# A change to a kernel

A Trainium2 kernel in Tile. Each change is traced through the code before it is run; then its result is given, and at the end why.

## The inputs

From the reference program:

~~~python
D_MODEL = 1024
BATCH = 1
SEQ = 1024
DEPTH = 1
N_MEM = 256
EPS = 1e-6
HEAD_DIM = 64
DIL_PATTERNS = ((128, 1), (512, 4), (2048, 16))
N_GROUPS = len(DIL_PATTERNS)
ATTN_SLOTS = 4
ATTN_HEADS = N_GROUPS * ATTN_SLOTS
ATTN_WIDTH = ATTN_HEADS * HEAD_DIM
ATTN_OUT = ATTN_SLOTS * HEAD_DIM
ROT_DIM = HEAD_DIM // 4
ROPE_THETA = 500000.0
CONV_WIDTH = 768
CONV_K = 3
MEM_HEADS = 4
MEM_HEAD_DIM = 128
MEM_WIDTH = MEM_HEADS * MEM_HEAD_DIM
N_BRANCH = 3
IN_SIZES = (ATTN_WIDTH, ATTN_WIDTH, ATTN_WIDTH, CONV_WIDTH, CONV_WIDTH, CONV_WIDTH,
            MEM_WIDTH, N_BRANCH * D_MODEL)
IN_COLS = sum(IN_SIZES)
IN_SPLITS = tuple(int(c) for c in np.cumsum(IN_SIZES)[:-1])
N_EXPERT_GROUPS = 4
EXPERTS_PER_GROUP = 8
N_EXPERTS = N_EXPERT_GROUPS * EXPERTS_PER_GROUP
TOP_K = 2
EXPERT_FF = 512
MOE_BLOCK = 256
kernel_name = 'hybrid_dilated_conv_mem_hmoe_block'
~~~

The reference program's inputs, by name, type and shape:

~~~text
x: float32 [1, 1024, 1024]
mem: float32 [1, 256, 1024]
positions: int32 [1, 1024]
g_mix: float32 [1, 1024]
g_mem: float32 [1, 1024]
w_in: float32 [1, 1024, 8192]
g_qn_attn: float32 [1, 64]
g_kn_attn: float32 [1, 64]
w_conv: float32 [1, 3, 768]
w_mem_kv: float32 [1, 1024, 1024]
g_qn_mem: float32 [1, 128]
g_kn_mem: float32 [1, 128]
w_proj_attn: float32 [1, 256, 1024]
w_proj_conv: float32 [1, 768, 1024]
w_proj_mem: float32 [1, 512, 1024]
w_out: float32 [1, 1024, 1024]
g_ffn: float32 [1, 1024]
w_router_group: float32 [1, 1024, 4]
b_router_group: float32 [1, 4]
w_router_expert: float32 [1, 1024, 32]
b_router_expert: float32 [1, 32]
w_gate: float32 [1, 32, 1024, 512]
w_up: float32 [1, 32, 1024, 512]
w_down: float32 [1, 32, 512, 1024]
~~~

## The kernel

This version passes the check below. Parts that the changes do not touch are left out, as marked.

~~~python
import math
from fractions import Fraction
from contextlib import ExitStack
import numpy as np
import concourse.bass as bass
import concourse.tile as tile
from concourse import mybir
from concourse.masks import make_identity
from concourse._compat import with_exitstack
F32 = mybir.dt.float32
F32R = mybir.dt.float32r
BF = mybir.dt.bfloat16
# ... lines 13 to 19 left out
P = 128
S = 1024
D = 1024
NT = S // P
KT = D // P
# ... lines 25 to 27 left out
HD = 64
ROT = 16
THETA = 500000.0
DILS = (1, 4, 8)
# ... lines 32 to 39 left out
class WStream:
# ... lines 41 to 52 left out
        t = self.raw.tile([P, 512], F32, name="wraw", tag="wraw")
# ... lines 54 to 60 left out
    def _split(self):
# ... lines 62 to 67 left out
        self.nc.scalar.activation(t[:, 0, :n], r, AF.Copy)
# ... lines 69 to 90 left out
class Emit:
# ... lines 92 to 94 left out
    def later(self, n, fn):
        self.q.append((self.t + n, len(self.q), fn))
    def _due(self, all_=False):
        while True:
            for k, (t, _, fn) in enumerate(self.q):
# ... lines 100 to 107 left out
    def unit(self, fn):
        while self.a and self.a[0][0] <= self.t:
            self.a.pop(0)[1]()
        fn()
        self.t += 1
        self._due()
# ... lines 114 to 120 left out
def tile_hybrid_block(ctx, tc, x, mem, positions, g_mix, g_mem, w_in, g_qn_attn, g_kn_attn,
# ... lines 122 to 132 left out
    const = ctx.enter_context(tc.tile_pool(name="const", bufs=1))
# ... lines 134 to 136 left out
    r8 = ctx.enter_context(tc.tile_pool(name="r8", bufs=6))
    m8 = ctx.enter_context(tc.tile_pool(name="m8", bufs=2))
    mm = ctx.enter_context(tc.tile_pool(name="mm", bufs=4, space=PSUM))
    tr = ctx.enter_context(tc.tile_pool(name="tr", bufs=2, space=PSUM))
# ... lines 141 to 145 left out
    E = Emit()
# ... lines 147 to 150 left out
    def bank(name="mmb"):
        return mm.tile([P, 512], F32, name=name, tag="mm")
    def trb(name="trb"):
        return tr.tile([P, 512], F32, name=name, tag="tr")
# ... lines 155 to 157 left out
        return small.tile(shape, dt, name=name, tag=name, **({"bufs": bufs} if bufs else {}))
# ... lines 159 to 183 left out
    def mm3(ps, l, r, first, last):
        (lh, ll), (rh, rl) = l, r
        nc.tensor.matmul(ps, lhsT=lh, rhs=rh, start=first, stop=False)
        nc.tensor.matmul(ps, lhsT=lh, rhs=rl, start=False, stop=False)
        nc.tensor.matmul(ps, lhsT=ll, rhs=rh, start=False, stop=last)
    def split(hi, lo, src, g=None):
        if g is None:
            nc.scalar.activation(hi, src, AF.Copy)
            nc.vector.tensor_tensor(lo, src, hi.bitcast(F32), OP.subtract)
        else:
            nc.scalar.activation(hi, src, AF.Copy, scale=g)
            nc.vector.scalar_tensor_tensor(lo, src, g, hi.bitcast(F32), op0=OP.mult, op1=OP.subtract)
    ident = const.tile([P, P], F32, name="ident")
    make_identity(nc, ident)
    gT = const.tile([P, 2, KT], F32, name="gT")
# ... lines 199 to 201 left out
    wraw = dense.enter_context(tc.tile_pool(name="wrawp", bufs=5))
# ... lines 203 to 208 left out
    def plan_qk(g):
        W["qk", g] = []
        for kt in range(KT):
# ... lines 212 to 218 left out
            gch = [blk(w_in_k, 2 * c, 2, C_GATE + b * 1024 + cb * 256, 256) for c in range(4)]
            pch = [blk(wpk, 2 * c, 2, cb * 256, 256) for c in range(nk // 2)]
            W["proj", b].append((gch, pch))
    def plan_conv():
        W["conv"] = []
        for j in range(6):
            W["conv"].append([ws.add([3, 128], [
                (0, 384, (3, 128),
                 w_in_k[:, kt, C_CONV:C_CONV + 2304].rearrange("p (s c) -> p s c", s=3)
                 [:, :, j * 128:(j + 1) * 128])]) for kt in range(KT)])
    def plan_wide(key, wk, c0):
        W[key] = [blk(wk, kt, 1, c0, 512) for kt in range(KT)]
    w_kv_k = w_mem_kv.rearrange("(k p) c -> p k c", p=P)
    def plan_v(g):
        W["v", g] = [blk(w_in_k, 2 * c, 2, C_V + g * 256, 256) for c in range(4)]
    plan_qk(0)
    plan_v(0)
    plan_v(1)
    plan_qk(1)
    plan_v(2)
    plan_wide("mk", w_kv_k, 0)
    plan_wide("mv", w_kv_k, 512)
    plan_qk(2)
    W["gate0"] = [[blk(w_in_k, 2 * c, 2, C_GATE + cb * 256, 256) for c in range(4)]
                  for cb in range(4)]
    w_pa_k = w_proj_attn.rearrange("(k p) c -> p k c", p=P)
    W["proj0"] = [blk(w_pa_k, 0, 2, cb * 256, 256) for cb in range(4)]
    plan_conv()
    plan_proj(1, w_proj_conv, 6)
    plan_wide("qm", w_in_k, C_QM)
    plan_proj(2, w_proj_mem, 4)
    w_out_k = w_out.rearrange("(k p) c -> p k c", p=P)
    for h in range(2):
        plan_wide(("out", h), w_out_k, h * 512)
    MH = 128
    msc = MH ** -0.5
    hT = [r8.tile([P, 2, S], F32R, name=f"hT{k}", tag="r8") for k in range(6)]
    hT += [m8.tile([P, 2, S], F32R, name=f"hT{k}", tag="m8") for k in range(6, 8)]
    def hcols(kt, sl):
        return hT[kt][:, 0, sl], hT[kt][:, 1, sl]
    def head_norm(pool, ps, g_tile, bufs):
# ... lines 260 to 262 left out
        nc.vector.tensor_reduce(ss, sq.rearrange("p (h d) -> p h d", d=MH), AX.X, OP.add)
        y = rsqrt(ss, 4, 1.0 / MH)
        qn = pool.tile([P, 4, MH], F32, name="mqn", tag="mqn", bufs=bufs)
        nc.vector.tensor_tensor(qn, ps.rearrange("p (h d) -> p h d", d=MH),
                                y[:, :, None].to_broadcast([P, 4, MH]), OP.mult)
        nc.gpsimd.tensor_tensor(qn, qn, g_tile[:, None, :].to_broadcast([P, 4, MH]), OP.mult)
        return qn
    xt = [a8("xt") for _ in range(4)]
    xrow = [xt[i // 2][:, i % 2] for i in range(NT)]
    for i in range(4):
        nc.sync.dma_start(xrow[i], x[i * P:(i + 1) * P])
    ws.start()
    for i in range(4, NT):
        nc.sync.dma_start(xrow[i], x[i * P:(i + 1) * P])
    xm = b8("xm")
    at = ExitStack()
    atc = at.enter_context(tc.tile_pool(name="atc", bufs=1))
# ... lines 280 to 286 stand in the diff
    def x_square(half, i):
        square(ssx_[half], i, xrow[4 * half + i])
    def x_scale(half):
        y = rsqrt(ssx_[half], 4, 1.0 / D)
        for i in range(4):
            r = xrow[4 * half + i]
            if i % 2:
                nc.scalar.activation(r, r, AF.Copy, scale=y[:, i:i + 1])
            else:
                nc.vector.tensor_scalar(r, r, y[:, i:i + 1], None, op0=OP.mult)
    def x_piece(half, kt):
        o = slice(half * 512, (half + 1) * 512)
        p = trb() if kt % 2 else smb()
        for a in range(4):
            nc.tensor.transpose(p[:, a * P:(a + 1) * P], xrow[4 * half + a][:, kt * P:(kt + 1) * P],
                                ident)
        split(hT[kt][:, 0, o], hT[kt][:, 1, o], p, gT[:, 0, kt:kt + 1])
    cs = atc.tile([P, 2, NT, 8], F32, name="cs")
    def rope_tables():
# ... lines 306 to 315 left out
        def parts(unit, bits, n):
            c, rem = [], unit
# ... lines 318 to 328 left out
        def turns(n, a, unit):
            nc.gpsimd.tensor_scalar(n, a, float(1 / unit), MAGIC, op0=OP.mult, op1=OP.add)
# ... lines 331 to 345 left out
            nc.gpsimd.tensor_tensor(ang, ang, tt, OP.add)
        for v in CA[5:]:
            less(ang, n1, v)
        wrap(ang)
        nc.gpsimd.tensor_scalar(ang, ang, 3.1415925, -3.1415925, op0=OP.min, op1=OP.max)
        def sines():
            nc.vector.tensor_scalar(tt, ang, -1.0, None, op0=OP.mult)
            nc.vector.tensor_tensor(tt, ang, tt, OP.max)
            hp = float(np.float32(math.pi / 2))
            nc.vector.tensor_scalar(tt, tt, -1.0, hp, op0=OP.mult, op1=OP.add)
            nc.vector.tensor_scalar(tt, tt, float(math.pi / 2 - hp), None, op0=OP.add)
            nc.scalar.activation(cs[:, 1], ang, AF.Sin)
            nc.scalar.activation(cs[:, 0], tt, AF.Sin)
        return sines
    og = {}
    jp = atc.tile([P, 256], F32, name="jp")
# ... lines 362 to 368 stand in the diff
    gqk = atc.tile([P, 2, HD], F32, name="gqk")
    nc.gpsimd.dma_start(gqk[:, 0], bc_rows(g_qn_attn, HD))
    nc.gpsimd.dma_start(gqk[:, 1], bc_rows(g_kn_attn, HD))
# ... lines 372 to 377 stand in the diff
        nc.vector.tensor_scalar(maskE[64:128], jp[64:128, :128], 0.0, None, op0=OP.is_le)
        nc.gpsimd.iota(par, pattern=[[1, 128]], base=128, channel_multiplier=-1)
        nc.vector.tensor_scalar(par, par, 1, None, op0=OP.bitwise_and)
        nc.vector.tensor_scalar(mask3, par, 0.0, None, op0=OP.is_equal)
        for m_ in (maskI, maskE, mask3):
            nc.vector.tensor_scalar(m_, m_, -1.0, -NEG, op0=OP.add, op1=OP.mult)
        nc.gpsimd.dma_start(gkm, bc_rows(g_kn_mem, MH))
        for kk in range(3):
            nc.gpsimd.dma_start(wc[:, :, kk], w_conv[0, kk].rearrange("(j p) -> p j", p=P))
        nc.scalar.activation(st([P, 1], "nb1", bufs=1), ident[:, 0:1], AF.Exp)
    PVLAG = (2, 2, 2)
    qT, kT, vv, statg = {}, {}, {}, {}
    def qk_chain(g, t, ps):
        dil = DILS[g]
        sq = smb("sq")
# ... lines 393 to 396 left out
        qn = atp.tile([P, 8, HD], F32, name="qn", tag="qn", bufs=3)
        nc.vector.tensor_tensor(qn, ps.rearrange("p (h d) -> p h d", d=HD),
                                y[:, :, None].to_broadcast([P, 8, HD]), OP.mult)
        qv = qn.rearrange("p (s h) d -> p s h d", s=2)
        nc.gpsimd.tensor_tensor(qv, qv, gqk[:, :, None, :].to_broadcast([P, 2, 4, HD]), OP.mult)
        rot = qn[:, :, 0:ROT].rearrange("p h (s e) -> p h s e", s=2)
        rA = atp.tile([P, 8, 2, 8], F32, name="rA", tag="rA", bufs=1)
        rB = atp.tile([P, 8, 2, 8], F32, name="rB", tag="rB", bufs=1)
# ... lines 405 to 410 left out
        def tp():
            if t == 0:
                qT[g], kT[g] = a8("qT"), a8("kT")
            p = trb()
            qf = qn.rearrange("p h d -> p (h d)")
            for c in range(4):
                nc.tensor.transpose(p[:, c * P:(c + 1) * P], qf[:, c * P:(c + 1) * P], ident)
            n = P // dil
            L = S // dil
            for c, dst in ((0, qT[g]), (1, kT[g])):
                for pr in range(2):
                    src = p[:, (2 * c + pr) * P:(2 * c + pr + 1) * P].rearrange(
                        "p (i r) -> p r i", r=dil)
                    d = dst[:, pr].rearrange("p (r i) -> p r i", r=dil)[:, :, t * n:(t + 1) * n]
                    if c == 0:
# ... lines 426 to 432 stand in the diff
            def u():
                if (g, t) == (0, 0):
                    ws.pump(2)
                    for kt in range(4):
                        x_piece(0, kt)
                        ws.pump(kt > 0)
                ps = bank()
                for kt in range(KT):
                    w = ws.get(W["qk", g][kt])
                    mm3(ps, hcols(kt, slice(t * P, (t + 1) * P)), (w[:, 0], w[:, 1]),
                        kt == 0, kt == KT - 1)
                    if t == NT - 1:
                        ws.done(W["qk", g][kt], kt % 2)
                    if (g, t) == (0, 0) and kt + 4 < KT:
                        x_piece(0, kt + 4)
                        x_square(1, kt)
                        ws.pump()
                    if g == 0 and t in (2, 3) and kt % 2:
                        x_piece(1, 4 * (t - 2) + kt // 2)
                if (g, t) == (0, 0):
                    x_scale(1)
                    sines()
                    nc.sync.dma_start(xm, mem.rearrange("(a p) d -> p a d", p=P))
                qk_chain(g, t, ps)
                ws.pump()
            return u
# ... lines 459 to 488 stand in the diff
            memT.extend([b8("memT", F32R), b8("memT", F32R)])
        p = trb()
        for b_ in range(2):
            for a in range(2):
                kt = 2 * kp + b_
                nc.tensor.transpose(p[:, (2 * b_ + a) * P:(2 * b_ + a + 1) * P],
                                    xm[:, a, kt * P:(kt + 1) * P], ident)
        for b_ in range(2):
            kt = 2 * kp + b_
            v_ = memT[kt // 4].rearrange("p s (k m) -> p s k m", k=4)
            split(v_[:, 0, kt % 4], v_[:, 1, kt % 4], p[:, b_ * 256:(b_ + 1) * 256],
                  gT[:, 1, kt:kt + 1])
        if kp == 3:
            ss = st([P, 2], "ssr2", bufs=1)
            for a in range(2):
                square(ss, a, xm[:, a])
            mrs.append(rsqrt_pool(ss, 2, 1.0 / D))
            t0s.close()
    def mem_kv(key, m_):
        def u():
            ps = bank()
            for kt in range(KT):
                w = ws.get(W[key][kt])
                v_ = memT[kt // 4].rearrange("p s (k m) -> p s k m", k=4)
                c = slice(m_ * P, (m_ + 1) * P)
                mm3(ps, (v_[:, 0, kt % 4, c], v_[:, 1, kt % 4, c]), (w[:, 0], w[:, 1]),
                    kt == 0, kt == KT - 1)
                if m_ == 1:
                    ws.done(W[key][kt], kt % 2)
            stg = atp.tile([P, 512], F32, name="stg", tag="stg", bufs=1)
            r = mrs[0][:, m_:m_ + 1]
            if key == "mv":
# ... lines 521 to 527 stand in the diff
                ss = st([P, 4], "ssm4")
                nc.vector.tensor_reduce(ss, sq, AX.X, OP.add)
                y = rsqrt_pool(ss, 4, 1.0 / MH)
                nc.gpsimd.tensor_tensor(qn, qn, y[:, :, None].to_broadcast([P, 4, MH]), OP.mult)
                nc.gpsimd.tensor_tensor(qn, qn, gkm[:, None, :].to_broadcast([P, 4, MH]), OP.mult)
                def tp():
                    stg = atp.tile([P, 512], F32, name="stg", tag="stg", bufs=1)
                    p = trb()
                    for h in range(4):
                        nc.tensor.transpose(p[:, h * P:(h + 1) * P], qn[:, h], ident)
                    nc.vector.tensor_copy(stg, p)
                    nc.gpsimd.dma_start(
                        kv_d[:, 0:D].rearrange("p (h m) -> p h m", h=4)[:, :, m_ * P:(m_ + 1) * P],
                        stg.rearrange("p (h m) -> p h m", h=4))
                E.later(6, tp)
            ws.pump()
        return u
# ... lines 545 to 548 left out
    def softmax_unit(ps, nh, nk, mask, qt, h0, g):
        pt = atp.tile([P, 512], F32, name="pt", tag="pt", bufs=4)
        sg = statg[g]
        for h in range(nh):
            c = slice(h * nk, (h + 1) * nk)
# ... lines 554 to 558 left out
        for h in range(nh):
            c = slice(h * nk, (h + 1) * nk)
# ... lines 561 to 563 left out
    def pT_of(pt):
        p = trb()
        for c in range(4):
            nc.tensor.transpose(p[:, c * P:(c + 1) * P], pt[:, c * P:(c + 1) * P], ident)
        r = atp.tile([P, 512], F32, name="pTs", tag="pTs")
        nc.scalar.activation(r, p, AF.Copy)
        return r
    def att_units(g):
        dil = DILS[g]
        L = S // dil
        units = []
        q, k = qT[g], kT[g]
        v = vv[g].rearrange("p a (t c) -> p (a t) c", c=256)
        og[g] = b8(f"og{g}")
        ov = og[g].rearrange("p a (i r) -> p a r i", r=dil)
        sel = lambda T_, h: T_[(h % 2) * 64:(h % 2 + 1) * 64, h // 2]
        def four():
            b_ = [bank(), bank()]
            return [b_[h % 2][:, (h // 2) * P:(h // 2 + 1) * P] for h in range(4)]
        def interior(r, i0, kt0, qt, pr):
            t0_ = r * L + i0
            def u():
                ps = [bank()[:, :256] for _ in range(2)]
                for h in range(2):
                    nc.tensor.matmul(ps[h],
                                     lhsT=sel(q, 2 * pr + h)[:, t0_:t0_ + P],
                                     rhs=sel(k, 2 * pr + h)[:, kt0 * P:kt0 * P + 256],
                                     start=True, stop=True)
                pt = softmax_unit(ps, 2, 256, maskI, qt, 2 * pr, g)
                def pv():
                    r_ = pT_of(pt)
                    def fin():
                        po = smb("po")
                        for h in range(2):
                            for kb in range(2):
                                c = (2 * h + kb) * P
                                nc.tensor.matmul(
                                    po[h * 64:(h + 1) * 64, :P],
                                    lhsT=v[:, kt0 + kb, (2 * pr + h) * 64:(2 * pr + h + 1) * 64],
                                    rhs=r_[:, c:c + P], start=(kb == 0), stop=(kb == 1))
                        nc.vector.tensor_copy(ov[:, pr, r, i0:i0 + P], po[:, :P])
                    E.later(1, fin)
                E.ahead(PVLAG[g], pv)
                ws.pump()
            units.append(u)
        def edge(r, kt_hi, kt_lo, qt):
            base = r * L
            def u():
                ps = four()
                for h in range(4):
                    for s, (i0, kt_) in enumerate(((L - 64, kt_hi), (0, kt_lo))):
                        nc.tensor.matmul(ps[h][s * 64:(s + 1) * 64],
                                         lhsT=sel(q, h)[:, base + i0:base + i0 + 64],
                                         rhs=sel(k, h)[:, kt_ * P:(kt_ + 1) * P],
                                         start=True, stop=True)
                pt = softmax_unit(ps, 4, P, maskE, qt, 0, g)
                def pv():
                    r_ = pT_of(pt)
                    def fin():
                        po = smb("po")
                        for h in range(4):
                            for s, kt_ in enumerate((kt_hi, kt_lo)):
                                c = (h // 2) * P + s * 64
                                nc.tensor.matmul(
                                    po[(h % 2) * 64:(h % 2 + 1) * 64, c:c + 64],
                                    lhsT=v[:, kt_, h * 64:(h + 1) * 64],
                                    rhs=r_[:, h * P + s * 64:h * P + s * 64 + 64],
                                    start=True, stop=True)
                        pv_ = po[:, :256].rearrange("p (a c) -> p a c", a=2)
                        nc.vector.tensor_copy(ov[:, :, r, L - 64:L], pv_[:, :, :64])
                        nc.vector.tensor_copy(ov[:, :, r, 0:64], pv_[:, :, 64:])
                    E.later(1, fin)
                E.ahead(PVLAG[g], pv)
                ws.pump()
            units.append(u)
        def diag(T):
            def u():
                ps = four()
                for h in range(4):
                    nc.tensor.matmul(ps[h],
                                     lhsT=sel(q, h)[:, T * P:(T + 1) * P],
                                     rhs=sel(k, h)[:, T * P:(T + 1) * P], start=True, stop=True)
                pt = softmax_unit(ps, 4, P, mask3, T, 0, g)
                def pv():
                    r_ = pT_of(pt)
                    def fin():
                        po = smb("po")
                        for h in range(4):
                            nc.tensor.matmul(
                                po[(h % 2) * 64:(h % 2 + 1) * 64, (h // 2) * P:(h // 2 + 1) * P],
                                lhsT=v[:, T, h * 64:(h + 1) * 64], rhs=r_[:, h * P:(h + 1) * P],
                                start=True, stop=True)
                        nc.vector.tensor_copy(ov[:, :, T, :],
                                              po[:, :256].rearrange("p (a i) -> p a i", a=2))
                    E.later(1, fin)
                E.ahead(PVLAG[g], pv)
                ws.pump()
# ... lines 661 to 666 left out
        elif g == 1:
# ... lines 668 to 675 left out
    def put_stats(g):
# ... lines 677 to 683 left out
        elif g == 1:
# ... lines 685 to 690 left out
    def att_group(g, before, fillers, at):
        statg[g] = st([P, NT, 2, 4], "statg", bufs=2)
        for u in qk_units(g):
            E.unit(u)
        for u in before:
            E.unit(u)
        units = att_units(g)
        for i, u in enumerate(units):
            while at and at[0] == i:
                E.unit(fillers.pop(0))
                at.pop(0)
            E.unit(u)
        for u in fillers:
            E.unit(u)
        E.later(4, lambda: put_stats(g))
# ... lines 706 to 728 left out
    def combine(ftp, ee, sel, oT1):
        fT = ftp.tile([12, S], F32, name="fT")
        for hf in range(2):
            p = trb()
            for a in range(4):
                nc.tensor.transpose(p[:12, a * P:(a + 1) * P],
                                    ee[:, hf * 4 + a].rearrange("p g h -> p (g h)"), ident)
            nc.scalar.activation(fT[:, hf * 512:(hf + 1) * 512], p[:12], AF.Copy)
        for pr in range(2):
            oT[pr] = b8("oT0", F32R) if pr == 0 else oT1
            for hf in range(2):
                def u(pr=pr, hf=hf):
                    o = slice(hf * 512, (hf + 1) * 512)
                    for g in range(3):
                        ps = bank()
                        nc.tensor.matmul(ps, lhsT=sel[:, 2 * g + pr].rearrange("p a c -> p (a c)"),
                                         rhs=fT[:, o], start=True, stop=True)
                        nc.vector.tensor_tensor(og[g][:, pr, o], og[g][:, pr, o], ps, OP.mult)
                        if g:
                            nc.gpsimd.tensor_tensor(og[0][:, pr, o], og[0][:, pr, o],
                                                    og[g][:, pr, o], OP.add)
                    split(oT[pr][:, 0, o], oT[pr][:, 1, o], og[0][:, pr, o])
                E.later(1 + 2 * pr + hf, u)
    merged = []
    def gate_steps(chunks, jj, o, last, cuts=()):
        pg = bank()
        for kt in range(KT):
            w = ws.get(chunks[kt // 2])
            c = (kt % 2) * 256 + jj * P
            mm3(pg, (w[:, 0, c:c + P], w[:, 1, c:c + P]), hcols(kt, o), kt == 0, kt == KT - 1)
# ... lines 759 to 765 left out
    def proj_mm(chunks, nk, zT, jj, o, last):
        pp = bank()
        for kt in range(nk):
            w = ws.get(chunks[kt // 2])
            c = (kt % 2) * 256 + jj * P
            mm3(pp, (w[:, 0, c:c + P], w[:, 1, c:c + P]), (zT[kt][:, 0, o], zT[kt][:, 1, o]),
# ... lines 772 to 775 left out
    halves = [(jj, hf, slice(hf * 512, (hf + 1) * 512), jj == 1 and hf == 1)
              for jj in range(2) for hf in range(2)]
    def gate0(cb, jj, hf, o, last, raw=False, cuts=()):
# ... lines 779 to 782 left out
        def end():
            pg = next(g)
            if len(merged) <= cb:
                E.flush()
                merged.append(a8("merged"))
            m_ = merged[cb][:, jj, o]
            if raw:
                nc.scalar.activation(m_, pg, AF.Copy)
                E.later(40, lambda: nc.scalar.activation(m_, m_, AF.Sigmoid))
            else:
                nc.scalar.activation(m_, pg, AF.Sigmoid)
            ws.pump()
        return [step] * len(cuts) + [end]
    def proj0(cb, jj, hf, o, last):
        def u():
            pp = proj_mm([W["proj0"][cb]], 2, oT, jj, o, last)
            m_ = merged[cb][:, jj, o]
            nc.vector.tensor_tensor(m_, pp, m_, OP.mult)
            ws.pump()
        E.unit(u)
    def project(b, nk, zT, tp_, mid=None, gates={}):
        for cb in range(4):
            gch, pch = W["proj", b][cb]
            for jj, hf, o, last in halves:
                def u(jj=jj, hf=hf, o=o, last=last, cb=cb, gch=gch, pch=pch):
                    pg = gates.pop((cb, jj, hf), None) or gate_mm(gch, jj, o, last)
                    sg = tp_.tile([P, 512], F32, name="sg", tag="sg")
                    nc.scalar.activation(sg, pg, AF.Sigmoid)
                    if mid and last and cb == 3:
                        mid()
                    pp = proj_mm(pch, nk, zT, jj, o, last)
                    m_ = merged[cb][:, jj, o]
                    nc.vector.tensor_tensor(sg, pp, sg, OP.mult)
                    nc.gpsimd.tensor_tensor(m_, m_, sg, OP.add)
                    ws.pump()
                E.unit(u)
    gate_units = [(cb,) + h for cb in range(4) for h in halves]
# ... lines 820 to 835 stand in the diff
    for u in sum(g0[4:6], []):
        E.unit(u)
    at.close()
    with tc.tile_pool(name="oT1p", bufs=1) as o1p:
        oT1 = o1p.tile([P, 2, S], F32R, name="oT1")
        with tc.tile_pool(name="ftp", bufs=1) as ftp:
            ee, sel = group_weights(ftp)
            for u in sum(g0[6:10], []):
                E.unit(u)
            combine(ftp, ee, sel, oT1)
            for u in sum(g0[10:], []):
                E.unit(u)
            assert not (E.q or E.a)
        for g_ in gate_units:
            proj0(*g_)
    with tc.tile_pool(name="zp", bufs=1) as zp:
        zT = [b8(f"zT{j}", F32R) for j in range(4)]
        zT += [zp.tile([P, 2, S], F32R, name=f"zT{j}", tag=f"zT{j}") for j in range(4, 6)]
        with tc.tile_pool(name="cvp", bufs=1) as cv:
# ... lines 855 to 857 left out
            for j in range(6):
                cxs = {}
                def cpart(s, hf, j=j):
                    ps = bank()
                    o = slice(hf * 512, (hf + 1) * 512)
                    for kt in range(KT):
                        w = ws.get(W["conv"][j][kt])
                        c = s * P
                        mm3(ps, (w[:, 0, c:c + P], w[:, 1, c:c + P]), hcols(kt, o),
                            kt == 0, kt == KT - 1)
                        if s == 1 and hf == 1:
                            ws.done(W["conv"][j][kt])
                    if s == 0:
                        cxs[hf] = cv.tile([P, 512], F32, name="cx", tag="cx", bufs=2)
                        nc.scalar.activation(cxs[hf], ps, AF.Copy)
                    elif s == 2:
                        nc.vector.tensor_tensor(up[:, 1 + hf * 512:1 + (hf + 1) * 512], ps, cxs[hf],
                                                OP.mult)
                    else:
                        y = cv.tile([P, 512], F32, name="yc", tag="cx", bufs=2)
                        nc.scalar.activation(y, up[:, hf * 512:hf * 512 + 512], AF.Copy,
# ... lines 879 to 886 left out
                for s in (0, 2, 1):
                    for hf in range(2):
                        E.unit(lambda s=s, hf=hf: cpart(s, hf))
        with tc.tile_pool(name="pjc", bufs=2) as pj:
# ... lines 891 to 899 left out
    gqm = mp.tile([P, MH], F32, name="gqm")
    nc.gpsimd.dma_start(gqm, bc_rows(g_qn_mem, MH))
# ... lines 902 to 905 left out
    def mem_q(t):
        ps = bank()
        for kt in range(KT):
            w = ws.get(W["qm"][kt])
            mm3(ps, hcols(kt, slice(t * P, (t + 1) * P)), (w[:, 0], w[:, 1]), kt == 0, kt == KT - 1)
# ... lines 911 to 916 left out
    def mem_qT(t):
        qn = mq.pop(t)
        p = trb()
        for h in range(4):
            nc.tensor.transpose(p[:, h * P:(h + 1) * P], qn[:, h], ident)
        qm = mpt.tile([P, 4, P], F32, name="qm", tag="qm", bufs=1)
        nc.scalar.activation(qm, p.rearrange("p (h m) -> p h m", h=4), AF.Copy)
        return qm
    def mem_s(t, qm):
        sps, nbs = [], []
        for hp in range(2):
            ps = bank()
# ... lines 929 to 936 left out
        def softmax():
            dns = []
            for hp in range(2):
                pt = mpt.tile([P, 512], F32, name="mpP", tag="mpP", bufs=4)
                dn = st([P, 2], "mdn")
                for h in range(2):
                    c = slice(h * 256, (h + 1) * 256)
# ... lines 944 to 947 left out
            for hp in range(2):
                nc.vector.reciprocal(dns[hp], dns[hp])
                pv_ = mP[t, hp].rearrange("p (h m) -> p h m", h=2)
                nc.gpsimd.tensor_tensor(pv_, pv_, dns[hp][:, :, None].to_broadcast([P, 2, 256]),
                                        OP.mult)
        return softmax
    def mem_pT(t, hp):
        pt = mP.pop((t, hp))
        p = trb()
        for c in range(4):
            nc.tensor.transpose(p[:, c * P:(c + 1) * P], pt[:, c * P:(c + 1) * P], ident)
        r_ = mpt.tile([P, 512], F32, name="mPT", tag="mPT", bufs=1)
        nc.scalar.activation(r_, p, AF.Copy)
        return r_
    def mem_pv(t, hp, r_):
        tok = slice(t * P, (t + 1) * P)
# ... lines 964 to 975 left out
        jj, hf, o, last = halves[i]
# ... lines 977 to 980 left out
    for t in range(NT + 3):
        def u(t=t):
            q = mem_q(t) if t < NT else mem_fill(t - NT)
            a, b = t - 2, t - 3
            next(q)
            qm = mem_qT(a) if 0 <= a < NT else None
            if carry:
                mem_pv(*carry.pop())
            if t == NT + 2:
                r_ = mem_pT(b, 0)
            next(q)
            soft = mem_s(a, qm) if qm is not None else None
            next(q)
            if 0 <= b and t < NT + 2:
                r_ = mem_pT(b, 0)
            if soft:
                soft()
            next(q)
            if b >= 0:
                mem_pv(b, 0, r_)
                carry.append((b, 1, mem_pT(b, 1)))
            for _ in q:
                pass
            if t < NT:
                mq[t] = head_norm(mpt, mq[t], gqm, 2)
            ws.pump()
        E.unit(u)
    mem_pv(*carry.pop())
    mps.close()
    def msplit(t):
        m_ = m8.tile([P, 2, KT, P], F32R, name="mt", tag="m8")
        for cb in range(4):
            c = slice(2 * cb, 2 * cb + 2)
            split(m_[:, 0, c], m_[:, 1, c], merged[cb][:, :, t * P:(t + 1) * P])
        return m_
# ... lines 1016 to 1019 left out
    iob = post.tile([P, P], BF, name="iob")
    iot = post.tile([P, NE], F32, name="iot")
    tri = post.tile([P, P], BF, name="tri")
    ones = post.tile([P, P], BF, name="ones")
    pcol = post.tile([P, 1], F32, name="pcol")
    aux = post.tile([P, NT, 9], BF, name="aux")
    base = post.tile([P, 9], BF, name="base")
# ... lines 1027 to 1038 left out
    wr = op_.tile([P, KT, 36], F32, name="wr")
    gfT = op_.tile([P, KT], F32, name="gfT")
# ... lines 1041 to 1048 left out
    def router_consts():
        nc.gpsimd.tensor_tensor(wr, wr, gfT[:, :, None].to_broadcast([P, KT, 36]), OP.mult)
# ... lines 1051 to 1053 left out
        for t_ in xe:
            nc.gpsimd.memset(t_, 0.0)
# ... lines 1056 to 1066 left out
    E.later(4, router_loads)
    E.later(6, router_consts)
# ... lines 1069 to 1072 left out
    class XStream:
# ... lines 1074 to 1106 left out
        def split(self, eng=None):
# ... lines 1108 to 1110 left out
            nc.scalar.activation(t[:, 0], src, AF.Copy)
# ... lines 1112 to 1149 left out
    class Routing:
        def __init__(self, pool):
# ... lines 1152 to 1156 left out
            self.M = T("Mh", [P, 2, NT, NE], BF)
# ... lines 1158 to 1200 left out
        def rest(self):
# ... lines 1202 to 1230 left out
            for k in range(3):
                part = aux[:, :, 3 + 2 * k:5 + 2 * k].rearrange("p t c -> p c t")
                nc.vector.tensor_copy(part, r)
                if k < 2:
                    nc.vector.tensor_tensor(r, r, part, OP.subtract)
    RT = {}
    def slot_rows(pool, e, engs):
        RT[e] = []
        for i in range(NT):
            R = pool.tile([P, CAP], BF, name="R", tag="R", bufs=8)
# ... lines 1241 to 1250 left out
    def slots(e, weights=True, rows=True):
# ... lines 1252 to 1254 left out
        for i, R in enumerate(RT.pop(e)):
            nc.tensor.matmul(v[:, o:n], lhsT=R, rhs=aux[:, i, o:n], start=False, stop=(i == NT - 1))
        es = slice(e, e + 1)
# ... lines 1258 to 1277 left out
    def scale_rows(t, y):
        h2 = H2.pop(t)
        nc.scalar.activation(h2, h2, AF.Copy, scale=y)
        nc.scalar.dma_start(hbuf[t * P:(t + 1) * P], h2)
    H2 = {}
    def tail(t, hf):
        xr = x1[t // 2][:, t % 2]
        o = slice(hf * 512, (hf + 1) * 512)
# ... lines 1286 to 1288 left out
        if hf == 1:
# ... lines 1290 to 1292 left out
            elif t == NT - 2:
# ... lines 1294 to 1307 left out
        def tp():
            if (hf, t) == (1, NT - 1):
                xT = last[:, 1, 0:512]
            else:
                xT = op_.tile([P, 512], F32, name="x1T", tag="x1T")
            p = trb()
            for a in range(4):
                nc.tensor.transpose(p[:, a * P:(a + 1) * P],
                                    xr[:, hf * 512 + a * P:hf * 512 + (a + 1) * P], ident)
            nc.scalar.activation(xT, p, AF.Copy)
            def lgt():
                ps = smb("lgp")
                for a in range(4):
                    nc.tensor.matmul(ps[:, :36], lhsT=xT[:, a * P:(a + 1) * P],
                                     rhs=wr[:, 4 * hf + a], start=(a == 0), stop=(a == 3))
                if hf == 0:
                    nc.vector.tensor_copy(lg[:, t], ps[:, :36])
                else:
                    nc.vector.tensor_tensor(lg[:, t], ps[:, :36], lg[:, t], OP.add)
            return lgt
        return norm, tp
    route = Routing(post)
    late = {}
    for hf in range(2):
        for t in range(NT):
            def u(t=t, hf=hf):
# ... lines 1334 to 1336 left out
                m_ = mts.pop((hf, t))
                ps = bank()
                for kt in range(KT):
                    w = ws.get(W["out", hf][kt])
                    mm3(ps, (m_[:, 0, kt], m_[:, 1, kt]), (w[:, 0], w[:, 1]),
                        kt == 0, kt == KT - 1)
                    if t == NT - 1:
                        ws.done(W["out", hf][kt])
                    if kt == 2 and "tp" in late:
                        late["lgt"] = late.pop("tp")()
# ... lines 1347 to 1357 left out
                norm, late["tp"] = tail(t, hf)
# ... lines 1359 to 1362 left out
                elif hf == 1 and t == 7:
                    late["norm"] = norm
                elif hf == 1 and t % 2:
# ... lines 1366 to 1370 left out
            E.unit(u)
    E.flush()
# ... lines 1373 to 1377 left out
    lgt = late["tp"]()
# ... lines 1379 to 1385 left out
    slots(0, weights=False)
    gather(0)
    slot_rows(moe, 1, (nc.vector,))
    slots(1, weights=False)
    gather(1)
    slot_rows(moe, 2, (nc.vector,))
    slots(2, weights=False)
# ... lines 1393 to 1397 left out
    def xeT(e):
        v = xe[e % 2][:CAP].rearrange("p (c a) -> p a c", a=KT)
        t = m8.tile([P, 2, KT, CAP], F32R, name="xT", tag="m8")
        for q in range(2):
            p = trb()[:, :4 * CAP]
            for a in range(4):
                nc.tensor.transpose(p[:, a * CAP:(a + 1) * CAP], v[:, 4 * q + a], ident[:CAP, :CAP])
# ... lines 1405 to 1407 left out
    def proj_e(k, e, mid=None):
        ps = bank()[:CAP]
        t = XT[e]
        for a in range(KT):
# ... lines 1412 to 1415 left out
            c = slice((a % 2) * 512, (a % 2 + 1) * 512)
            mm3(ps, (t[:, 0, a], t[:, 1, a]), (w[:, 0, c], w[:, 1, c]), a == 0, a == KT - 1)
# ... lines 1418 to 1421 left out
        ps = proj_e(0, e, (lambda: actT_e(e - 1)) if e else None)
# ... lines 1423 to 1425 left out
        ps = proj_e(1, e)
# ... lines 1427 to 1429 left out
    def actT_e(e):
        v = ACT_.pop(e).rearrange("p (c a) -> p a c", a=4)
        p = trb()[:, :4 * CAP]
        for a in range(4):
            nc.tensor.transpose(p[:, a * CAP:(a + 1) * CAP], v[:, a], ident[:CAP, :CAP])
        t = moe.tile([P, 4, CAP], F32, name="aT", tag="aT")
        nc.scalar.activation(t, p.rearrange("p (a c) -> p a c", a=4), AF.Copy)
        AT[e] = t
    def down_e(e):
        t = AT.pop(e)
        ps = [bank()[:CAP], bank()[:CAP]]
# ... lines 1441 to 1449 left out
        for h in range(2):
            nc.scalar.activation(y[:, h * 512:(h + 1) * 512], ps[h], AF.Copy,
# ... lines 1452 to 1463 left out
        slots(e, rows=False)
# ... lines 1465 to 1472 left out
    for e in range(NE):
# ... lines 1474 to 1478 left out
        elif e:
# ... lines 1480 to 1487 left out
        elif e == 1:
            late_weights(2, 4)
        elif e == 2:
# ... lines 1491 to 1495 left out
    def overflow():
        ov = ExitStack()
        op_ = ov.enter_context(tc.tile_pool(name="ovf", bufs=1))
        T = lambda name, sh, dt=F32: op_.tile(sh, dt, name=name)
# ... lines 1500 to 1502 left out
        for k_ in (1, 2, 4, 8, 16):
            nc.vector.tensor_copy(cu2, cum)
            nc.vector.tensor_tensor(cum[:, k_:], cu2[:, k_:], cu2[:, :NE - k_], OP.add)
# ... lines 1506 to 1515 left out
        with tc.For_i(0, n_ovf, 1):
# ... lines 1517 to 1535 left out
            for i in range(NT):
                R = op_.tile([P, P], BF, name="o_R", tag="o_R", bufs=2)
# ... lines 1538 to 1563 left out
            xT = T("o_xT", [P, KT, P])
            v = xo.rearrange("p (c a) -> p a c", a=KT)
            for q in range(2):
                p = trb()
                for a in range(4):
                    nc.tensor.transpose(p[:, a * P:(a + 1) * P], v[:, 4 * q + a], ident)
# ... lines 1570 to 1578 left out
            for src in (g_r, u_r):
                ps = bank()
# ... lines 1581 to 1589 left out
            p = trb()
            av = gs.rearrange("p (c a) -> p a c", a=4)
            for a in range(4):
                nc.tensor.transpose(p[:, a * P:(a + 1) * P], av[:, a], ident)
            aT = T("o_aT", [P, 4, P])
            nc.vector.tensor_copy(aT, p.rearrange("p (a c) -> p a c", a=4))
            py = [bank(), bank()]
# ... lines 1597 to 1603 left out
            for c in range(2):
                o = slice(c * 512, (c + 1) * 512)
# ... lines 1606 to 1618 left out
def kernel(**inputs):
# ... lines 1620 to 1629 left out
    for i, (shape, dtype) in enumerate(_OUTS):
# ... lines 1631 to 1636 left out
~~~

## The check

Each version is built for the chip and then run in the instruction-level simulator with its race detector on. The run must end, and the outputs must be finite and agree with the reference within bounds. A version can fail by a data race, a semaphore race, a deadlock, NaN or inf, wrong values, a read of memory that it has not written, or a refusal by the build. The simulator fills memory that was never written with NaN and refuses most reads of bytes that still belong to an earlier tile. Tile gives a tile its slot at its first write; tiles of one tag take their slots in the order in which the code first writes them, while other ready work may be reordered; a deadlock over slots is found when the kernel is built. The race detector takes semaphore waits and drains, with what follows from them, as order. Queue order serves between TensorE's matmuls and transposes, except in the row-tile case below; on another engine it does not order a compute instruction's write after an earlier compute instruction's read, whatever the distance. It also counts as data races, when nothing orders them, two engines on one PSUM bank and 32-partition quadrant, reads included; two matmuls from different row tiles of one tiling mode into one bank and quadrant; and two Pool instructions in which different Q7 cores both read or both write the same 16 partitions, the cores being counted from each operand's start partition. A wait on an engine's compute instruction covers its earlier compute instructions. Most reads of SBUF or PSUM bytes last written under another tensor's name are refused, padding included.

## Change 1, to the kernel above

~~~diff
--- before.py
+++ after.py
@@ -280,7 +280,8 @@
     atp = at.enter_context(tc.tile_pool(name="atp", bufs=2))
     t0s = ExitStack()
     t0 = t0s.enter_context(tc.tile_pool(name="t0", bufs=1))
-    junk = atp.tile([P, 512], F32, name="stg", tag="stg", bufs=1).bitcast(BF)
+    stg0 = atp.tile([P, 512], F32, name="stg", tag="stg", bufs=1)
+    junk = stg0.bitcast(BF)
     def square(ss, i, r):
         nc.scalar.activation(junk, r, AF.Square, accum_out=ss[:, i:i + 1])
     ssx_ = [st([P, 4], "ssr4", bufs=2) for _ in range(2)]
@@ -362,7 +363,6 @@
     maskI = atc.tile([P, 256], F32, name="maskI")
     maskE = atc.tile([P, 128], F32, name="maskE")
     mask3 = atc.tile([P, 128], F32, name="mask3")
-    mtmp = atc.tile([P, 256], F32, name="mtmp")
     par = atc.tile([P, 128], I32, name="par")
     gkm = atc.tile([P, MH], F32, name="gkm")
     wc = const.tile([P, 6, 3], F32, name="wc")
@@ -372,6 +372,7 @@
     def att_consts():
         nc.gpsimd.iota(jp, pattern=[[1, 256]], base=0, channel_multiplier=-1,
                        allow_small_or_imprecise_dtypes=True)
+        mtmp = stg0[:, :256]
         nc.vector.tensor_scalar(mtmp, jp, 0.0, None, op0=OP.is_ge)
         nc.vector.scalar_tensor_tensor(maskI, jp, 128.0, mtmp, op0=OP.is_le, op1=OP.mult)
         nc.vector.tensor_scalar(maskE[0:64], jp[0:64, :128], 0.0, None, op0=OP.is_ge)
@@ -426,7 +427,7 @@
                         nc.scalar.activation(d, src, AF.Copy)
                     else:
                         nc.vector.tensor_copy(d, src)
-        lag = {NT - 2: 4, NT - 1: 6} if g == 0 else {t_: 4 for t_ in range(NT - 3, NT)}
+        lag = {NT - 2: 3, NT - 1: 4} if g == 0 else {t_: 4 for t_ in range(NT - 3, NT)}
         E.later(4 if t == 0 else lag.get(t, 3), tp)
     def qk_units(g):
         def unit(t):
@@ -459,30 +460,66 @@
         return [unit(t) for t in range(NT)]
     def v_units(g):
         dil = DILS[g]
-        def vcols(kt, part, T):
-            h = hT[kt][:, part]
+        vts = {}
+        def turn(p, ct, T):
             if dil == 1:
-                return h[:, T * P:(T + 1) * P]
-            if dil == 4:
-                return h.rearrange("p (i r) -> p r i", r=4)[:, T // 2, (T % 2) * P:(T % 2 + 1) * P]
-            return h.rearrange("p (i r) -> p r i", r=8)[:, T, :]
-        def unit(T):
-            def u():
-                if T == 0:
+                c = vts[ct, T // 4][:, (T % 4) * P:(T % 4 + 1) * P]
+            elif dil == 4:
+                c = vts[ct, T % 2].rearrange("p (i r) -> p r i", r=4)[:, T // 2]
+            else:
+                c = vts[ct, T // 4][:, (T % 4) * P:(T % 4 + 1) * P]
+            nc.tensor.transpose(p, c, ident)
+        def keep(ct, hf, ps):
+            if dil < 8:
+                vts[ct, hf] = atp.tile([P, 512], F32, name="vT", tag="vT", bufs=3)
+                nc.scalar.activation(vts[ct, hf], ps, AF.Copy)
+                return
+            for k in range(2):
+                def f(k=k):
+                    if hf == 0:
+                        vts[ct, k] = atp.tile([P, 512], F32, name="vT", tag="vT", bufs=3)
+                    d = vts[ct, k].rearrange("p (r i) -> p r i", r=4)[:, :, 64 * hf:64 * hf + 64]
+                    s_ = ps.rearrange("p (i r) -> p r i", r=8)[:, 4 * k:4 * k + 4]
+                    if k:
+                        nc.vector.tensor_copy(d, s_)
+                    else:
+                        nc.scalar.activation(d, s_, AF.Copy)
+                if k:
+                    E.later(0, f)
+                else:
+                    f()
+        def tp(ct, q):
+            def f():
+                if g not in vv:
                     vv[g] = a8("vv")
                 v = vv[g].rearrange("p a (t c) -> p (a t) c", c=256)
-                ps = bank()[:, :256]
+                p = trb()
+                for a in range(4):
+                    turn(p[:, a * P:(a + 1) * P], ct, 4 * q + a)
+                d = v[:, 4 * q:4 * q + 4, ct * P:(ct + 1) * P]
+                pv_ = p.rearrange("p (a c) -> p a c", a=4)
+                if q:
+                    nc.scalar.activation(d, pv_, AF.Copy)
+                else:
+                    nc.vector.tensor_copy(d, pv_)
+            return f
+        def unit(ct, hf):
+            o = slice(hf * 512, (hf + 1) * 512)
+            def u():
+                ps = bank()
                 for kt in range(KT):
                     w = ws.get(W["v", g][kt // 2])
-                    o = (kt % 2) * 256
-                    mm3(ps, (vcols(kt, 0, T), vcols(kt, 1, T)),
-                        (w[:, 0, o:o + 256], w[:, 1, o:o + 256]), kt == 0, kt == KT - 1)
-                    if T == NT - 1 and kt % 2:
+                    c = (kt % 2) * 256 + ct * P
+                    mm3(ps, (w[:, 0, c:c + P], w[:, 1, c:c + P]), hcols(kt, o), kt == 0, kt == KT - 1)
+                    if ct == 1 and hf == 1 and kt % 2:
                         ws.done(W["v", g][kt // 2], 0)
-                nc.scalar.activation(v[:, T], ps, AF.Copy)
+                keep(ct, hf, ps)
+                if hf == 1:
+                    for q in range(2):
+                        E.later(1, tp(ct, q))
                 ws.pump()
             return u
-        return [unit(T) for T in range(NT)]
+        return [unit(ct, hf) for ct in range(2) for hf in range(2)]
     memT, mrs = [], []
     def mem_rows(kp):
         if kp == 0:
@@ -521,7 +558,7 @@
                 nc.scalar.activation(stg, ps, AF.Copy, scale=r)
                 nc.gpsimd.dma_start(kv_d[:, D + m_ * 512:D + (m_ + 1) * 512], stg)
             else:
-                qn = atp.tile([P, 4, MH], F32, name="mkn", tag="mkn", bufs=2)
+                qn = atp.tile([P, 4, MH], F32, name="mkn", tag="qn", bufs=3)
                 nc.scalar.activation(qn.rearrange("p h d -> p (h d)"), ps, AF.Copy, scale=r)
                 sq = stg.rearrange("p (h d) -> p h d", d=MH)
                 nc.gpsimd.tensor_tensor(sq, qn, qn, OP.mult)
@@ -820,16 +857,16 @@
     def first_v(i, u):
         def f():
             u()
-            if i == 1:
+            if i == 0:
                 att_consts()
-            if 2 < i < 7:
-                mem_rows(i - 3)
+            if i:
+                for kp in ((0,), (1, 2), (3,))[i - 1]:
+                    mem_rows(kp)
         return f
-    att_group(0, [first_v(i, u) for i, u in enumerate(v_units(0))], v_units(1),
-              [1, 2, 4, 6, 8, 10, 12, 14])
-    v2 = v_units(2)
-    att_group(1, v2[:4], v2[4:] + [mem_kv(k_, m_) for k_ in ("mk", "mv") for m_ in range(2)],
-              [0, 1, 3, 5, 7, 8, 9, 11])
+    att_group(0, [first_v(i, u) for i, u in enumerate(v_units(0))],
+              v_units(1), [2, 5, 8, 11])
+    att_group(1, v_units(2), [mem_kv(k_, m_) for k_ in ("mk", "mv") for m_ in range(2)],
+              [1, 4, 7, 10])
     g0 = [gate0(*g_, raw=i < 4, cuts=((3,), (3,), (1, 3, 5), (1, 3, 5))[i] if i < 4 else ())
           for i, g_ in enumerate(gate_units)]
     att_group(2, g0[0] + g0[1], g0[2] + g0[3], [0, 1, 2, 3, 4, 5, 6])
~~~

### Trace

1. Hunks in order.
 - `stg0` now names the tile of tag "stg"; `junk` is its bf16 bitcast.
 - `mtmp` (1 KiB in `atc`) goes. In `att_consts` it becomes `stg0[:, :256]`.
 - The `lag` for g == 0 becomes 3 for t=6 and 4 for t=7.
 - `v_units` is rewritten. It now computes v transposed, four units (ct, hf) per group, each with a full [P,512] bank. It copies to new "vT" tiles (3 x 2 KiB), turns them through `trb()` and writes `vv`.
 - `mkn` moves from its own tag (2 x 2 KiB) to tag "qn", bufs 3.
 - `first_v` and the two `att_group` calls are re-timed for four v units.

2. `stg0`. It is first written by `square` through `junk`. `mtmp` writes 256 fp32 columns and the next DVE line reads exactly those, so the value read is the one just written, under the same tile. The later `square(ss, a, xm[:, a])` in `mem_rows(3)` overwrites it, and Tile orders that after the DVE read. Could the next "stg" tile take the single slot too early? `mem_kv` makes it in group 1, after every printed use of `stg0`, so the release precedes it. All uses of `mtmp` on printed lines are in `att_consts`.

3. Lags. In group 0, qk unit t runs at E.t = t and the v units at 8 to 11. `tp` of t=7 is due at 11, and `tp` of t=6 at 9. Attention starts at E.t = 12, so whether the left-out `_due` compares with <= or <, both are traced before it. The old lag 6 gave 13, which four v units would no longer cover; the change to 4 answers that.
 For the "qn" slots, qn(t) reuses the slot of t-3. `tp` of t-3 with lag 3 comes after unit t-1. For t=0 the lag is 4 as before, so qn(3) waits on transposes traced later. Those depend only on qn(0), a free "tr" bank and the `qT`/`kT` slots, whose `xt` reads are earlier matmul-side work not needing qn(3). No cycle appears.

4. Matmul shapes. `mm3(ps, (w[:, 0, c:c + P], ...), hcols(kt, o), ...)` has stationary [128,128] and moving [128,512] F32R. The output is [128,512] fp32 = 2048 bytes, one bank. `c` is 0..255 for even kt and 256..511 for odd kt, with ct choosing the 128-column half, which matches the 256-wide packing of two kt per block. `start` is on kt=0 only and `last` on kt=7. `done` falls on odd kt of unit (1,1), once per chunk and after the last read of that chunk. `hT` columns 512 to 1023 are written by `x_piece(1, ...)` at t=2 and 3, before E.t = 8.

5. Token order of `turn`.
 - dil 1: tile T takes columns (T%4)*128 of half T//4; for T=5 that is tokens 640..767. Right.
 - dil 4: the old code took r=T//2, i from (T%2)*128, that is tokens 4i+r within half T%2. `vts[ct, T % 2]...[:, T // 2]` gives that.
 - dil 8: each half has 64 tokens per r. `d` puts half hf at 64*hf for r = 4k..4k+3, and T=6 reads k=1, r index 2. Both halves are written, so all 512 columns are defined.
 The transposed block has tokens on partitions and 128 channels in the free dimension. `d` is [P,4,128] at tiles 4q..4q+3, columns ct*128. Four (ct, q) pairs cover all 8 x 256 elements of `vv`.

6. Deferred k=1 copy. Could `tp` run before it? `E.later(0, f)` is appended in `keep`, ahead of both `E.later(1, tp(...))`, and has the smaller due value; by queue order or by due time f comes first. Lines 100 to 107 are left out, but neither reading reverses this. With hf=0, f allocates `vts[ct, 1]`, and hf=1 is a later unit, so the key exists.

7. "vT" slots. For g=0: (0,0), (0,1), (1,0) take three slots. (1,1) needs the slot of (0,0), whose reader `tp(0, 0)` was queued in unit (0,1) and is traced by the end of unit (1,0) at the latest. For g=2: vts[0,0] and [0,1] are made in unit (0,0). Unit (1,0) makes [1,0] at once in the third slot and [1,1] at its end, behind `tp(0, *)` in the queue. No slot waits on work that needs it.

8. PSUM engines. For dil 8, ACT reads `ps` for k=0 and DVE for k=1 from the same bank. The Trainium skill's page on PSUM makes even read against read on one bank and quadrant a collision. Both are reads of one PSUM tensor, and Tile serializes a same-bank pair of two engines. The printed `split` has the same ACT-then-DVE pattern on one bank. In `tp` only one engine reads each `p`. Writes to `vv` by DVE (q=0) and ACT (q=1) are disjoint.

9. `vv` existence. It is now made in `tp(0, 0)`, queued in unit (0,1). Units (1,0) and (1,1) still follow, so `att_units` finds `vv[0]`. `vv[1]` comes from group 0's fillers, `vv[2]` from group 1's before list. The last `tp(1, *)` of group 0 is due at 12, and the first `pv` is two units after E.t = 12, so v is written before it is read. First-write order of the a8 tiles stays `qT0`, `kT0`, `vv0`, `vv1`, `qT1`, `kT1`, `vv2`.

10. `mkn`. [P,4,128] is the same 2 KiB as `qn`. The two mk units fall at fillers 1 and 4 of group 1, after its last qk `tp`. Their `tp` six units later releases them; at most two of three slots are held, and group 2's `qn` follows.

11. `first_v`. i=1..3 map to kp (0), (1,2), (3): each once, in order, before any `mem_kv`. `t0s.close()` comes at i=3, after `sines()` at E.t = 0. `att_consts` at i=0 precedes every mask use.

12. Space. +6144 bytes for vT, -4096 for mkn, -1024 for mtmp: +1024 bytes per partition. The pool total cannot be formed from the printed lines. `ws.pump` runs fewer times around v; `ws.get` is left out, so nothing can be charged to it.

13. Weighing. No race, slot cycle or wrong index was found. The riskiest new access is the dil 8 split copy of one bank by two engines with a deferred half; the queue order in step 6 and Tile's same-bank ordering close it. What remains is the unseen space margin of 1 KiB and the weight stream. The forecast is a pass.

Verdict before the run: it passes the check (chance of passing: 82 in 100).

### Result

The version passed the check. It also gave the right result on a Trainium2 chip.

## Why change 1 passed

A near version deadlocked:

~~~text
DeadlockException: Deadlock detected!
Tile stg_989 (needed by I-990, InstTensorScalarPtr from kernel.py::375) is waiting for a slot of tag 'stg' (without tag= or offset=, a tile's tag is its name) of pool 'atp' (bufs=1); all of that tag's slots are held by stg_148.
Tile wraw_1036 (needed by I-1037, InstDMACopy from kernel.py::58) is waiting for a slot of tag 'wraw' (without tag= or offset=, a tile's tag is its name) of pool 'wrawp' (bufs=5); all of that tag's slots are held by wraw_889, wraw_900, wraw_911, wraw_945, wraw_986.
[cut]
~~~

From that version to this one (the hunks that bear on the fault; 6 others are left out):

~~~diff
--- before.py
+++ after.py
@@ -281,5 +281,6 @@
     t0s = ExitStack()
     t0 = t0s.enter_context(tc.tile_pool(name="t0", bufs=1))
-    junk = atp.tile([P, 512], F32, name="stg", tag="stg", bufs=1).bitcast(BF)
+    stg0 = atp.tile([P, 512], F32, name="stg", tag="stg", bufs=1)
+    junk = stg0.bitcast(BF)
     def square(ss, i, r):
         nc.scalar.activation(junk, r, AF.Square, accum_out=ss[:, i:i + 1])
@@ -372,5 +373,5 @@
         nc.gpsimd.iota(jp, pattern=[[1, 256]], base=0, channel_multiplier=-1,
                        allow_small_or_imprecise_dtypes=True)
-        mtmp = atp.tile([P, 512], F32, name="stg", tag="stg", bufs=1)[:, :256]
+        mtmp = stg0[:, :256]
         nc.vector.tensor_scalar(mtmp, jp, 0.0, None, op0=OP.is_ge)
         nc.vector.scalar_tensor_tensor(maskI, jp, 128.0, mtmp, op0=OP.is_le, op1=OP.mult)
~~~

The place that could most easily have broken is tag "stg", which has `bufs=1`. The first tile is used through `junk` by `square`, and its last printed use is `square(ss, a, xm[:, a])` in `mem_rows(3)`, traced at v unit i=3. `att_consts` runs at i=0. In the near version `mtmp` was a second "stg" tile made there, so its first write needed the slot while the first tile still had a use to come. The message names exactly this: `stg_989`, needed by the `InstTensorScalarPtr`, waits, and `stg_148` holds the only slot.

`mtmp = stg0[:, :256]` asks for no second slot, so Tile has only write and read orders to keep. The next "stg" tiles come from `mem_kv`, after all printed uses of `stg0`. In the kernel before the change `mtmp` had its own tile.

Likely the circle closed because later work, among it the DVE half of `split` that frees "tr" banks, stayed behind the blocked DVE write, and the squares stayed behind that. The message is cut and does not show this link. The five held `wraw` tiles are likely a consequence.

The deciding rule, one slot until the holder's last use, comes from the slot rule of the check and the message. Six other hunks between the two versions are not printed, and no run shown tests them separately.

The trace in hindsight. Step 2 decided it: it asked whether the next "stg" tile could need the single slot too early, and found that `mem_kv` makes it only after the squares on `xm`. That is the very point the near version broke. The recounts hold: due values 9 and 11 for the last two group 0 `tp`, and +6144 - 4096 - 1024 = +1024 bytes. Step 13 ranked the dil 8 split copy as riskiest; the near run points to "stg" instead. Steps 3, 6 and 9 lean on left-out `Emit` lines, step 3 also on the unseen a8 pool. The build settles the doubts of step 12 about space and weight stream; the chip result supports the token order of step 5.

To carry over. When scratch moves into a tag with `bufs=1`, find the holder's last use in code order: a new tile first written before that use can deadlock, while a view of the held tile needs no slot.
